# Moving the router weights into the `square` scratch buffer with an earlier load, and relocating the scratch and table regions this displaces

A Trainium2 kernel in raw Bass, reviewed for correctness before it was run.

## The reference

~~~python
import math
import jax, jax.numpy as jnp
from jax import lax
import numpy as np
D_MODEL = 1024
BATCH = 1
SEQ = 512
DEPTH = 1
D_MIX = D_MODEL
ATT_WIDTH = D_MIX // 2
HGRN_WIDTH = D_MIX - ATT_WIDTH
ATT_HEADS = 4
ATT_VDIM = ATT_WIDTH // ATT_HEADS
ATT_QKDIM = ATT_VDIM // 2
HGRN_HEADS = 4
HGRN_VDIM = HGRN_WIDTH // HGRN_HEADS
HGRN_EXPAND = 128
HGRN_FDIM = HGRN_HEADS * HGRN_EXPAND
N_GROUPS = 4
EXPERTS_PER_GROUP = 8
TOP_K = 2
D_EXPERT = 512
ROPE_THETA = 10000.0
NORM_EPS = 1e-6
SUBLN_EPS = 1e-5
Q_BLOCK = 128
CHUNK = 64
IN_COLS = 3 * ATT_WIDTH + 3 * HGRN_FDIM + 2 * HGRN_WIDTH
kernel_name = 'hymba_diffattn_hgrn2_hmoe_encoder'
def rmsnorm(x, g, eps=NORM_EPS):
    xf = x.astype(jnp.float32)
    y = xf * lax.rsqrt(jnp.mean(xf * xf, axis=-1, keepdims=True) + eps)
    return (y * g.astype(jnp.float32)).astype(x.dtype)
def rope_tables(seq, dim):
    inv = ROPE_THETA ** (-jnp.arange(0, dim, 2, dtype=jnp.float32) / dim)
    ang = jnp.arange(seq, dtype=jnp.float32)[:, None] * inv[None, :]
    return jnp.cos(ang), jnp.sin(ang)
def apply_rope(x, cos, sin):
    half = x.shape[-1] // 2
    xf = x.astype(jnp.float32)
    x1, x2 = xf[..., :half], xf[..., half:]
    c = cos[None, :, None, None, :]
    s = sin[None, :, None, None, :]
    return jnp.concatenate([x1 * c - x2 * s, x1 * s + x2 * c], axis=-1).astype(x.dtype)
def diff_attention(qa, ka, va, lam_p, subln_g, lambda_init):
    B, T = qa.shape[0], qa.shape[1]
    q = qa.reshape(B, T, ATT_HEADS, 2, ATT_QKDIM)
    k = ka.reshape(B, T, ATT_HEADS, 2, ATT_QKDIM)
    v = va.reshape(B, T, ATT_HEADS, ATT_VDIM)
    cos, sin = rope_tables(T, ATT_QKDIM)
    q = apply_rope(q, cos, sin)
    k = apply_rope(k, cos, sin)
    lp = lam_p.astype(jnp.float32)
    lam = jnp.exp(jnp.sum(lp[0] * lp[1])) - jnp.exp(jnp.sum(lp[2] * lp[3])) + lambda_init
    scale = ATT_QKDIM ** -0.5
    nb = T // Q_BLOCK
    qb = q.reshape(B, nb, Q_BLOCK, ATT_HEADS, 2, ATT_QKDIM).transpose(1, 0, 2, 3, 4, 5)
    def block(qblk):
        s = jnp.einsum('bqhcd,bkhcd->bhcqk', qblk, k,
                       preferred_element_type=jnp.float32) * scale
        p = jax.nn.softmax(s, axis=-1)
        a = p[:, :, 0] - lam * p[:, :, 1]
        return jnp.einsum('bhqk,bkhv->bqhv', a.astype(v.dtype), v)
    o = lax.map(block, qb)
    o = o.transpose(1, 0, 2, 3, 4).reshape(B, T, ATT_HEADS, ATT_VDIM)
    o = rmsnorm(o, subln_g, SUBLN_EPS) * (1.0 - lambda_init)
    return o.reshape(B, T, ATT_WIDTH)
def gla_chunk_scan(q, k, v, logf):
    B, T, H, K = q.shape
    V = v.shape[-1]
    nc = T // CHUNK
    def to_chunks(a):
        a = a.astype(jnp.float32)
        return a.reshape(B, nc, CHUNK, H, a.shape[-1]).transpose(1, 0, 3, 2, 4)
    mask = jnp.tril(jnp.ones((CHUNK, CHUNK), dtype=bool))
    def step(S, xs):
        qc, kc, vc, gc = xs
        b = jnp.cumsum(gc, axis=2)
        o_inter = jnp.einsum('bhtk,bhkv->bhtv', qc * jnp.exp(b), S)
        diff = b[:, :, :, None, :] - b[:, :, None, :, :]
        decay = jnp.exp(jnp.where(mask[:, :, None], diff, -jnp.inf))
        A = jnp.einsum('bhtk,bhsk,bhtsk->bhts', qc, kc, decay)
        o = o_inter + jnp.einsum('bhts,bhsv->bhtv', A, vc)
        b_last = b[:, :, -1:, :]
        S = jnp.exp(b_last[:, :, 0, :])[..., None] * S + jnp.einsum(
            'bhsk,bhsv->bhkv', kc * jnp.exp(b_last - b), vc)
        return S, o
    S0 = jnp.zeros((B, H, K, V), jnp.float32)
    xs = (to_chunks(q), to_chunks(k), to_chunks(v), to_chunks(logf))
    _, o = lax.scan(step, S0, xs)
    return o.transpose(1, 0, 3, 2, 4).reshape(B, T, H, V)
def hgrn2_bidir(hq, hf_f, hf_b, hi, hg, lb_logits, layer_idx, gnorm_g):
    B, T = hq.shape[0], hq.shape[1]
    lb = jnp.cumsum(jax.nn.softmax(lb_logits.astype(jnp.float32), axis=1), axis=1)[:, layer_idx]
    q = jax.nn.silu(hq.astype(jnp.float32)).reshape(B, T, HGRN_HEADS, HGRN_EXPAND)
    v = hi.reshape(B, T, HGRN_HEADS, HGRN_VDIM)
    def gates(z, lbd):
        z = z.astype(jnp.float32)
        f = lbd + (1.0 - lbd) * jax.nn.sigmoid(z)
        k = (1.0 - lbd) * jax.nn.sigmoid(-z)
        shp = (B, T, HGRN_HEADS, HGRN_EXPAND)
        return k.reshape(shp), jnp.log(f).reshape(shp)
    k_f, g_f = gates(hf_f, lb[0])
    k_b, g_b = gates(hf_b, lb[1])
    o_f = gla_chunk_scan(q, k_f, v, g_f)
    flip = lambda a: jnp.flip(a, axis=1)
    o_b = flip(gla_chunk_scan(flip(q), flip(k_b), flip(v), flip(g_b)))
    o = (o_f + o_b).astype(hi.dtype)
    gate = jax.nn.silu(hg.reshape(B, T, HGRN_HEADS, HGRN_VDIM))
    o = rmsnorm(o, gnorm_g) * gate
    return o.reshape(B, T, HGRN_WIDTH)
def hier_moe(h, w_gr, b_gr, w_er, b_er, w_gate, w_up, w_down):
    B, T, D = h.shape
    xt = h.reshape(B * T, D)
    g_prob = jax.nn.softmax(jnp.dot(xt, w_gr).astype(jnp.float32) + b_gr.astype(jnp.float32), axis=-1)
    p_top, g_top = lax.top_k(g_prob, 1)
    p_g, g_idx = p_top[:, 0], g_top[:, 0]
    e_logits = jnp.einsum('nd,gde->nge', xt, w_er).astype(jnp.float32) + b_er.astype(jnp.float32)
    e_sel = jnp.take_along_axis(e_logits, g_idx[:, None, None], axis=1)[:, 0]
    e_prob = jax.nn.softmax(e_sel, axis=-1)
    top_w, top_i = lax.top_k(e_prob, TOP_K)
    top_w = top_w / jnp.sum(top_w, axis=-1, keepdims=True)
    w_e = jnp.sum(jax.nn.one_hot(top_i, EXPERTS_PER_GROUP, dtype=jnp.float32) * top_w[..., None], axis=1)
    combine = (jax.nn.one_hot(g_idx, N_GROUPS, dtype=jnp.float32)[:, :, None]
               * w_e[:, None, :] * p_g[:, None, None]).astype(xt.dtype)
    y = jnp.zeros_like(xt)
    for gi in range(N_GROUPS):
        a = jnp.einsum('nd,edf->nef', xt, w_gate[gi])
        u = jnp.einsum('nd,edf->nef', xt, w_up[gi])
        hid = jax.nn.silu(a) * u * combine[:, gi, :, None]
        y = y + jnp.einsum('nef,efd->nd', hid, w_down[gi])
    return y.reshape(B, T, D)
def setup_inputs(seed: int = 0) -> dict:
    key = jax.random.key(seed)
    ks = jax.random.split(key, 20)
    f32 = jnp.float32
    nrm = lambda k, shp, s: jax.random.normal(k, shp, f32) * s
    L, D, G, E, F = DEPTH, D_MODEL, N_GROUPS, EXPERTS_PER_GROUP, D_EXPERT
    return {
        'x': nrm(ks[0], (BATCH, SEQ, D), 1.0),
        'w_in': nrm(ks[1], (L, D, IN_COLS), D ** -0.5),
        'w_out': nrm(ks[2], (L, D_MIX, D), D_MIX ** -0.5),
        'g_mix': 1.0 + nrm(ks[3], (L, D), 0.02),
        'lam_params': nrm(ks[4], (L, 4, ATT_QKDIM), 0.1),
        'subln_g': 1.0 + nrm(ks[5], (L, ATT_VDIM), 0.02),
        'hgrn_gnorm_g': 1.0 + nrm(ks[6], (L, HGRN_VDIM), 0.02),
        'hgrn_lb': nrm(ks[7], (2, L + 1, HGRN_FDIM), 0.1),
        'g_ffn': 1.0 + nrm(ks[8], (L, D), 0.02),
        'w_gr': nrm(ks[9], (L, D, G), D ** -0.5),
        'b_gr': nrm(ks[10], (L, G), 0.01),
        'w_er': nrm(ks[11], (L, G, D, E), D ** -0.5),
        'b_er': nrm(ks[12], (L, G, E), 0.01),
        'w_gate': nrm(ks[13], (L, G, E, D, F), D ** -0.5),
        'w_up': nrm(ks[14], (L, G, E, D, F), D ** -0.5),
        'w_down': nrm(ks[15], (L, G, E, F, D), F ** -0.5),
        'g_final': 1.0 + nrm(ks[16], (D,), 0.02),
    }
def reference(x, w_in, w_out, g_mix, lam_params, subln_g, hgrn_gnorm_g, hgrn_lb, g_ffn,
              w_gr, b_gr, w_er, b_er, w_gate, w_up, w_down, g_final):
    widths = [ATT_WIDTH, ATT_WIDTH, ATT_WIDTH, HGRN_FDIM, HGRN_FDIM, HGRN_FDIM, HGRN_WIDTH, HGRN_WIDTH]
    splits = [int(s) for s in np.cumsum(widths)[:-1]]
    h_res = x
    for l in range(DEPTH):
        h = rmsnorm(h_res, g_mix[l])
        proj = jnp.dot(h, w_in[l])
        qa, ka, va, hq, hf_f, hf_b, hi, hg = jnp.split(proj, splits, axis=-1)
        lambda_init = 0.8 - 0.6 * math.exp(-0.3 * l)
        att = diff_attention(qa, ka, va, lam_params[l], subln_g[l], lambda_init)
        rec = hgrn2_bidir(hq, hf_f, hf_b, hi, hg, hgrn_lb, l, hgrn_gnorm_g[l])
        mix = jnp.dot(jnp.concatenate([att, rec], axis=-1), w_out[l])
        h_res = h_res + mix
        h_res = h_res + hier_moe(rmsnorm(h_res, g_ffn[l]), w_gr[l], b_gr[l], w_er[l], b_er[l],
                                 w_gate[l], w_up[l], w_down[l])
    return rmsnorm(h_res, g_final)
_drawn_inputs = setup_inputs
def setup_inputs(seed=0):
    import zlib
    import numpy as np
    out = dict(_drawn_inputs(seed))
    spreads = {}
    factors = {'lam_params': 91.472,
     'subln_g': 8.564,
     'hgrn_gnorm_g': 12.247,
     'hgrn_lb': 6.718,
     'b_gr': 24.059,
     'b_er': 19.931,
     'g_final': 23.401,
     'g_ffn': 5.352}
    for name, (base, spread) in spreads.items():
        noise = np.random.default_rng([zlib.crc32(name.encode()), seed]).standard_normal(out[name].shape)
        drawn = base * np.exp(spread * noise) if base else spread * noise
        out[name] = __import__('jax').numpy.asarray(drawn.astype(out[name].dtype))
    for name, factor in factors.items():
        out[name] = (out[name] * factor).astype(out[name].dtype)
    return out
~~~

## The kernel before

This version passed the check below.

Parts that the change does not touch are left out, as marked.

~~~python
from contextlib import ExitStack
import concourse.bass as bass
import numpy as np
from concourse import mybir
ALU = mybir.AluOpType
ACT = mybir.ActivationFunctionType
F32 = mybir.dt.float32
F32R = mybir.dt.float32r
I32 = mybir.dt.int32
X = mybir.AxisListType.X
P = 128
T = 512
D = 1024
NT = T // P
NK = D // P
H = 4
HD = 128
QD = 64
SLICES = 8
NG, NE, NX = 4, 8, 32
F = 512
NF = F // P
CAP = 64
MAXB = (2 * T - NX) // CAP + NX + 1
PREF = 2
TABW = MAXB + PREF
LEVELS = (64, 32, 16, 8, 4, 2)
NOPAIR = 1 << 20
SCALE = float(QD) ** -0.5
LAMBDA_INIT = 0.2
NEG = -3.0e38
def small_constants():
# ... lines 33 to 40 left out
    named = {
# ... lines 42 to 46 left out
        "ropes": np.concatenate([-sin, sin], -1).transpose(1, 0, 2).reshape(P, -1),
        "key4": every(np.arange(NG, 0, -1)),
        "key8": every(np.arange(NE, 0, -1)),
        "base": every(CAP * np.arange(NX)),
        "thr": every(CAP * np.arange(1, T // CAP)),
# ... lines 52 to 81 left out
def encoder_block(nc, a, out):
    const_at = small_constants()[1]
    scratch_h = nc.dram_tensor("normed_rows", [T, D], F32, kind="Internal").ap()
    scratch_y = nc.dram_tensor("pair_rows", [2 * T, D], F32, kind="Internal").ap()
# ... lines 86 to 93 left out
    with ctx:
        KB = 1024
        base = (nc.sbuf_base + 31) // 32 * 32
        end = nc.sbuf_usable_end - base
        def region(start, stop):
            cursor = [start]
            def place(name, shape, dt=F32):
# ... lines 101 to 105 left out
            return place
        x_sb = region(0, 16 * KB)("x_sb", [NT, D])
        mixer_x = region(0, 16 * KB)
        decay = mixer_x("decay", [2, 8, P])
        ke = mixer_x("ke", [2, 7, P])
        hT = region(16 * KB, 32 * KB)("hT", [NK, T])
        WE = 3 * NK * F
        ring_at = region(32 * KB, 128 * KB)
        ring = [ring_at(f"ring{p}", [WE]) for p in range(2)]
        front0 = region(32 * KB, 80 * KB)
        sums_sb = front0("sums_sb", [2, 8, P], F32R)
        picks_sb = front0("picks_sb", [2, 8, P])
# ... lines 118 to 123 left out
        state = front0("state", [P])
        sums_raw = region(32 * KB, 40 * KB)("sums_raw", [2, 8, P])
        front1 = region(80 * KB, 128 * KB)
        w_sb = front1("w_sb", [NK * SLICES * P])
        qk = front1("qk", [NT, 2 * HD])
        vq = front1("vq", [NT, 2 * HD])
        ig = front1("ig", [NT, 2 * HD])
        lng = front1("lng", [NT, 2, P])
        lng_lo = region(124 * KB, 128 * KB)("lng_lo", [NT, 2, P], F32R)
        x_part = region(80 * KB + 4 * NK * SLICES * P, 128 * KB)("x_part", [NT - 1, D])
        y_pairs = region(32 * KB, 64 * KB)("y_pairs", [NT, 2, D])
        keep = region(128 * KB, end)
        cst = keep("cst", [sum(n for _, n in const_at.values())])
        counters = keep("counters", [2, P], F32R)
        g_ffn = keep("g_ffn_sb", [D])
        g_fin = keep("g_fin_sb", [D])
        cols = keep("cols", [NK + 2])
        lam = keep("lam", [8])
        stat = keep("stat", [64])
        br = keep("br", [NG + NX])
        tab_token = keep("tab_token", [TABW, 1], I32)
        tab_pair = keep("tab_pair", [TABW, 1], I32)
        tab_weight = keep("tab_weight", [TABW, 1])
        eid = keep("eid", [MAXB - NX + 1], I32)
        idx_g = keep("idx_g", [2, 1], I32)
        idx_s = keep("idx_s", [2, 1], I32)
        wslot = keep("wslot", [2, 1])
        done_flag = keep("done_flag", [8])
        shared = 128 * KB + sum(
            (4 * n + 31) // 32 * 32 for n in
            (sum(n for _, n in const_at.values()), 2 * P, D, D, NK + 2, 8, 64, NG + NX, TABW, TABW, TABW,
             MAXB - NX + 1, 2, 2, 2, 8))
        front2 = region(shared, end)
        catT = front2("catT", [2 * H, T])
        qe = front2("qe", [3, 8, P])
        x2_pad = front2("x2_pad", [KB])
        lb1 = x2_pad[:, :].rearrange("p (d n) -> p d n", d=2)
        sg = front2("sg", [NT, 4, P])
        lb = front2("lb", [2, H * HD])
        oa = front2("oa", [NT, P])
        oh = front2("oh", [NT, P])
        square = front2("square", [D])
        junk = square[:, 576:704]
        turn = square[:, 704:960].rearrange("p (m f) -> p m f", m=4)
        dec = front2("dec", [8])
        lng_hi = front2("lng_hi", [NT, 2, P], F32R)
        va_now = front2("va_now", [NT, P])
        hi_now = front2("hi_now", [NT, P])
        gate_now = front2("gate_now", [NT, P])
        route_at = region(shared + 32 * KB, end)
        x2 = region(shared + 16 * KB, shared + 32 * KB)("x2", [NT, D])
        moe = region(shared, shared + 32 * KB)
        xg = [moe(f"xg{p}", [D]) for p in range(2)]
        xT = [moe(f"xT{p}", [NK, CAP]) for p in range(2)]
        sl = [moe(f"sl{p}", [F]) for p in range(2)]
        hid = [moe(f"hid{p}", [F]) for p in range(2)]
        hidT = [moe(f"hidT{p}", [NF, CAP]) for p in range(2)]
        ysb = [moe(f"ysb{p}", [D]) for p in range(2)]
        wr = region(shared, shared + 16 * KB)
        logit = route_at("logit", [NT, NG + NX])
        r_a = route_at("r_a", [NT * NX])
        r_b = route_at("r_b", [NT * NX])
        r_c = route_at("r_c", [NT * NX])
        po = route_at("po", [2, NT, NX])
        member = route_at("member", [NT, NX], F32R)
        slot = route_at("slot", [NT, NX])
        wide = route_at("wide", [512])
        scan = [route_at(f"scan{n}", [16 + NX]) for n in range(2)]
        table_at = region(shared + 4 * KB, shared + 16 * KB)
        in_place = table_at("in_place", [2 * NT, P])
        values = table_at("values", [2 * NT, 3, TABW])
        lgT = route_at("lgT", [NT, P])
        rs = route_at("rs", [96])
        ps = ctx.enter_context(nc.psum_tensor("ps", [P, 8, 512], F32))
        def cc(name):
            o, n = const_at[name]
            return cst[:, o:o + n]
        ident, before, ones = cc("ident"), cc("before"), cc("ones")
        router = wr("router", [NK, NG + NX])
        extra_gate = region(16 * KB, 32 * KB)("extra_gate", [NK * F])
        extra_rest = region(shared + 32 * KB, end)("extra_rest", [2 * NK * F])
        def sem(name):
            return ctx.enter_context(nc.semaphore(name))
        first_in = sem("first_in")
        const_in = sem("const_in")
        x_in = [sem(f"x_in{j}") for j in range(NT)]
        x_again = sem("x_again")
        tables_in = sem("tables_in")
        w_landed = [sem(f"w_landed{n}") for n in range(2)]
        wout_in = [sem(f"wout_in{n}") for n in range(2)]
        router_in = sem("router_in")
        rows_out = sem("rows_out")
        gate_in = [sem(f"gate_in{p}") for p in range(2)]
        up_in = [sem(f"up_in{p}") for p in range(2)]
        down_in = [sem(f"down_in{p}") for p in range(2)]
        extra_in = [sem(f"extra_in{n}") for n in range(3)]
        gathered = [sem(f"gathered{p}") for p in range(2)]
        scattered = [sem(f"scattered{p}") for p in range(2)]
        y_in = [sem(f"y_in{j}") for j in range(NT)]
        stored = sem("stored")
        prep = sem("prep")
        lb_exp = sem("lb_exp")
        x_sq = sem("x_sq")
        x_rstd = sem("x_rstd")
        x_normed = sem("x_normed")
        x_turned = sem("x_turned")
        hT_ready = sem("hT_ready")
        head_done = sem("head_done")
        projected = sem("projected")
        p0_left = sem("p0_left")
        p1_left = sem("p1_left")
        roped = sem("roped")
        raised = sem("raised")
        gated = sem("gated")
        silued = sem("silued")
        logged = sem("logged")
        split = sem("split")
        taken = sem("taken")
        turned_ps = sem("turned_ps")
        turned_sb = sem("turned_sb")
        scored = sem("scored")
# ... lines 245 to 273 left out
        residual = sem("residual")
        f_sq = sem("f_sq")
        f_rstd = sem("f_rstd")
        f_normed = sem("f_normed")
# ... lines 278 to 310 left out
        N_FIRST, N_CONST = 2, 9
        FIRST = P + 8
        STEPS = 8
        chunk_of = lambda i: i if i < NT else 2 * NT - 1 - i
        s_before = lambda i: i - (i > NT - 1)
        LAST = (NT - 1, 2 * NT - 1)
        PARTS = (2, 2, 2, 2, 1, 1, 1, 1, 1, 1, 0, 0, 2)
        parts_of = [range(sum(PARTS[:s]), sum(PARTS[:s + 1])) for s in range(len(PARTS))]
        LAST_PARTS = (0, 2, 2, 2, 1, 1, 1, 1, 1, 1, 1, 1, 2)
        last_parts_of = [range(sum(LAST_PARTS[:s]), sum(LAST_PARTS[:s + 1])) for s in range(len(PARTS))]
        last_pieces_of = [[u // 2 for u in r if u % 2] for r in last_parts_of]
        EARLY = [k for k in range(2 * H) if k % H < H - 1]
        LATE = [k for k in range(2 * H) if k % H == H - 1]
        BEGUN = range(2, 6)
# ... lines 325 to 327 left out
        gates_of = gates_of[:-2] + [gates_of[-2] + gates_of[-1]]
        turns_of = [[q for q in p if q < NT] for p in pieces_of]
        @block.sync
        def _(sp):
            def load_x(j):
                sp.dma_start(x_sb[:, j, :], x_tiles[:, j, :]).then_inc(x_in[j], 16)
            load_x(0)
            sp.dma_start(cst[:, 0:FIRST], a["c_small"][:, 0:FIRST]).then_inc(first_in, 16)
            sp.dma_start(cols[:, 0:NK], a["g_mix"][0].rearrange("(k p) -> p k", p=P),
                         allow_slow_non_contiguous=True).then_inc(first_in, 16)
            def load_head(h, n):
                for k in range(NK):
                    at = (2 * k + n) * 4 * P
                    sp.dma_start(w_sb[:, at:at + 4 * P].rearrange("p (s c) -> p s c", s=4),
                                 w_in[k, :, 4 * n:4 * n + 4, h, :]).then_inc(w_landed[n], 16)
            load_head(0, 0)
            for j in range(1, NT):
                load_x(j)
            sp.dma_start(cst[:, FIRST:], a["c_small"][:, FIRST:]).then_inc(const_in, 16)
            sp.dma_start(cols[:, NK:NK + 1], a["subln_g"][0].rearrange("(p o) -> p o", o=1),
                         allow_slow_non_contiguous=True).then_inc(const_in, 16)
            sp.dma_start(cols[:, NK + 1:NK + 2], a["hgrn_gnorm_g"][0].rearrange("(p o) -> p o", o=1),
                         allow_slow_non_contiguous=True).then_inc(const_in, 16)
            sp.dma_start(square[:, 0:4 * QD], a["lam_params"].rearrange("l a b -> l (a b)").to_broadcast([P, 4 * QD])).then_inc(const_in, 16)
            for d in range(2):
                for r, to in ((0, lb[:, d, :]), (1, lb1[:, d, :])):
                    sp.dma_start(to, a["hgrn_lb"][d, r:r + 1, :].to_broadcast([P, H * HD])).then_inc(const_in, 16)
            sp.dma_start(br[:, 0:NG], a["b_gr"].to_broadcast([P, NG])).then_inc(const_in, 16)
            load_head(0, 1)
            for d in range(2):
                sp.dma_start(sums_raw[:, d, :, :], a["c_sums"][d]).then_inc(tables_in, 16)
                sp.dma_start(picks_sb[:, d, :, :], a["c_picks"][d]).then_inc(tables_in, 16)
            sp.dma_start(br[:, NG:], a["b_er"].rearrange("l g e -> l (g e)").to_broadcast([P, NX])).then_inc(tables_in, 16)
            sp.dma_start(g_ffn[:, :], a["g_ffn"].to_broadcast([P, D])).then_inc(tables_in, 16)
            sp.dma_start(g_fin[:, :], a["g_final"].rearrange("(o n) -> o n", o=1).to_broadcast([P, D])).then_inc(tables_in, 16)
            with sp.Fori(1, H) as h:
                for n in range(2):
                    sp.wait_ge(projected, h * 8 - 4 + 4 * n)
                    load_head(h, n)
            sp.wait_ge(projected, H * 8)
            for k in EARLY + LATE:
                sp.dma_start(w_sb[:, k * D:(k + 1) * D], w_out[:, k, :]).then_inc(wout_in[k in LATE], 16)
            sp.wait_ge(turned_ps, 5 * H - 3)
            sp.wait_ge(taken, 3 * H)
            for j in range(NT):
                sp.dma_start(part_x(j), x_tiles[:, j, :]).then_inc(x_again, 16)
            sp.wait_ge(head_done, H)
            sp.wait_ge(cat_a, H)
            def load_in(q, e, half):
                at = half * (NK // 2) * F
                sp.dma_start(ring[q][:, at:at + NK // 2 * F], w_gate[e][:, at:at + NK // 2 * F]).then_inc(gate_in[q], 16)
                sp.dma_start(ring[q][:, NK * F + at:NK * F + at + NK // 2 * F],
                             w_up[e][:, at:at + NK // 2 * F]).then_inc(up_in[q], 16)
            def load_down(q, e):
                sp.dma_start(ring[q][:, 2 * NK * F:], w_down[e]).then_inc(down_in[q], 16)
            for half in range(2):
                load_in(0, 0, half)
            load_down(0, 0)
            sp.wait_ge(mixed, 2 * NT)
            sp.dma_start(router[:, :, 0:NG], a["w_gr"][0].rearrange("(k p) g -> p k g", p=P)).then_inc(router_in, 16)
            for g in range(NG):
                sp.dma_start(router[:, :, NG + g * NE:NG + (g + 1) * NE],
                             a["w_er"][0, g].rearrange("(k p) e -> p k e", p=P)).then_inc(router_in, 16)
            for half in range(2):
                load_in(1, 1, half)
            sp.wait_ge(residual, NT)
            load_down(1, 1)
            for j in range(NT):
                sp.wait_ge(f_normed, j + 1)
                sp.dma_start(scratch_h[j * P:(j + 1) * P, :], x2[:, j, :]).then_inc(rows_out, 16)
            sp.wait_ge(logitsT_ps, NT)
            sp.dma_start(extra_gate[:, :], w_gate[2]).then_inc(extra_in[0], 16)
            sp.wait_ge(routed, 1)
            for p in range(2):
                sp.wait_ge(gathered[p], 16)
            sp.dma_start(extra_rest[:, 0:NK * F], w_up[2]).then_inc(extra_in[1], 16)
            sp.dma_start(extra_rest[:, NK * F:], w_down[2]).then_inc(extra_in[2], 16)
            def refill(q, e, done):
                sp.wait_ge(gate_up_half, done)
                load_in(q, e, 0)
                sp.wait_ge(gate_up, done)
                load_in(q, e, 1)
                sp.wait_ge(down_done, done)
                load_down(q, e)
            refill(0, 3, 1)
            refill(1, 4, 2)
            with sp.Fori(2, NX // 2 - 1) as t:
                refill(0, 2 * t + 1, 2 * t)
                refill(1, 2 * t + 2, 2 * t + 1)
            refill(0, NX - 1, NX - 2)
            more = sp.value_load(eid[0:1, MAXB - NX:MAXB - NX + 1], min_val=0, max_val=MAXB - NX)
            with sp.Fori(NX // 2, MAXB // 2) as t:
                for p in range(2):
                    with sp.If(2 * t + (p - NX) < more):
                        e = sp.value_load(eid[0:1, bass.ds(2 * t + (p - NX), 1)], min_val=0, max_val=NX - 1)
                        refill(1 - p, e, 2 * t + p - 1)
            sp.wait_ge(all_scattered, 1)
            pair_tiles = scratch_y.rearrange("(j p c) d -> p j c d", p=P, c=2)
            for j in range(NT):
                sp.dma_start(y_pairs[:, j, :, :], pair_tiles[:, j, :, :]).then_inc(y_in[j], 16)
            for j in range(NT):
                sp.wait_ge(l_out, j + 1)
                sp.dma_start(out_tiles[:, j, :], x_sb[:, j, :]).then_inc(stored, 16)
            sp.wait_ge(stored, NT * 16)
        @block.gpsimd
        def _(pool):
            def rsqrt(dst, src):
                return pool.tensor_tensor(dst, src, cc("power")[:, 0:dst.shape[-1]], ALU.pow)
            def rstd(h, squared, done, at, eps):
                total, mean, to = (stat[:, n + at:n + at + 4] for n in (12, 20, 28))
                wait_apart(pool, x_rstd, 2 * NT, (squared, h * NT + NT))
                pool.tensor_scalar(mean, total, 1.0 / HD, eps, ALU.mult, ALU.add).then_inc(done, 1)
# ... lines 440 to 442 left out
            for j in range(NT):
                pool.wait_ge(x_sq, j + 1)
                pool.tensor_scalar(stat[:, 4 + j:5 + j], stat[:, j:j + 1], 1.0 / D, 1e-6, ALU.mult, ALU.add).then_inc(x_rstd, 1)
                pool.wait_ge(x_rstd, 2 * j + 1)
                rsqrt(stat[:, 8 + j:9 + j], stat[:, 4 + j:5 + j]).then_inc(x_rstd, 1)
            def silu_piece(g, q):
                j = q - NT
# ... lines 450 to 485 left out
            for j in range(NT):
                pool.wait_ge(f_sq, j + 1)
                pool.tensor_scalar(stat[:, 40 + j:41 + j], stat[:, 36 + j:37 + j], 1.0 / D, 1e-6, ALU.mult, ALU.add).then_inc(f_rstd, 1)
                pool.wait_ge(f_rstd, 2 * j + 1)
                rsqrt(stat[:, 44 + j:45 + j], stat[:, 40 + j:41 + j]).then_inc(f_rstd, 1)
            pool.wait_ge(tabled, 3)
            pool.wait_ge(rows_out, NT * 16)
# ... lines 493 to 527 left out
            def last_rstd(j):
                pool.wait_ge(l_sq, j + 1)
                pool.tensor_scalar(stat[:, 52 + j:53 + j], stat[:, 48 + j:49 + j], 1.0 / D, 1e-6, ALU.mult, ALU.add).then_inc(l_rstd, 1)
                pool.wait_ge(l_rstd, 2 * j + 1)
                rsqrt(stat[:, 56 + j:57 + j], stat[:, 52 + j:53 + j]).then_inc(l_rstd, 1)
            for j in range(NT):
                pool.wait_ge(y_in[j], 16)
# ... lines 535 to 538 left out
        R = {}
        @block.vector
        def _(dve):
            nb = lambda j: square[:, 512 + 2 * j:514 + 2 * j]
            al = lambda j: square[:, 528 + 2 * j:530 + 2 * j]
            rl = lambda j: square[:, 544 + 2 * j:546 + 2 * j]
            mx = square[:, 560:562]
            ratio = square[:, 562:563]
            for j in range(NT):
                for n in range(2):
# ... lines 549 to 583 left out
            def head(h, ahead):
# ... lines 585 to 610 left out
                for i in range(STEPS):
# ... lines 612 to 623 left out
                    if i == 3:
                        dve.wait_ge(att_o, h * NT + NT)
                        dve.wait_ge(att_rstd, h * 2 + 2)
                        dve.tensor_tensor(oa[:, :, :], oa[:, :, :], stat[:, 28:32].unsqueeze(2).to_broadcast([P, NT, P]),
                                          ALU.mult).then_inc(att_norm, 1)
                    if i < STEPS - 1:
# ... lines 630 to 637 left out
                dve.wait_ge(rec_rstd, h * 2 + 2)
                dve.tensor_tensor(oh[:, :, :], oh[:, :, :], stat[:, 32:36].unsqueeze(2).to_broadcast([P, NT, P]),
                                  ALU.mult).then_inc(rec_norm, 1)
                leave_slot(NT + STEPS)
# ... lines 642 to 686 left out
            dve.tensor_tensor(square[:, 256:384].rearrange("p (a c) -> p a c", a=2), lp[:, :, 0, :], lp[:, :, 1, :],
                              ALU.mult).then_inc(prep, 1)
            dve.wait_ge(prep, 1)
            dve.tensor_reduce(lam[:, 0:2], square[:, 256:384].rearrange("p (a c) -> p a c", a=2), X, ALU.add).then_inc(prep, 1)
            dve.tensor_tensor(lb[:, :, :].rearrange("p a b -> p (a b)"), x2_pad[:, :],
                              lb[:, :, :].rearrange("p a b -> p (a b)"), ALU.subtract).then_inc(prep, 1)
            dve.wait_ge(lb_exp, 2)
            dve.tensor_scalar(lb[:, :, :], lb[:, :, :], 1.0, None, ALU.add).then_inc(prep, 1)
            dve.wait_ge(prep, 4)
            dve.reciprocal(lb[:, :, :], lb[:, :, :]).then_inc(prep, 1)
            dve.wait_ge(prep, 5)
            dve.tensor_scalar(lb[:, :, :], lb[:, :, :], -1.0, None, ALU.add).then_inc(prep, 1)
            dve.tensor_tensor(lam[:, 5:6], lam[:, 3:4], lam[:, 2:3], ALU.subtract).then_inc(prep, 1)
            dve.wait_ge(prep, 7)
            dve.tensor_scalar(lam[:, 4:5], lam[:, 5:6], -LAMBDA_INIT, None, ALU.add).then_inc(prep, 1)
            dve.tensor_scalar(cols[:, NK:NK + 1], cols[:, NK:NK + 1], 1.0 - LAMBDA_INIT, None, ALU.mult).then_inc(prep, 1)
            dve.wait_ge(prep, 9)
            for q in range(2, 2 * NT):
                leave_piece(0, q)
            dve.wait_ge(tables_in, 7 * 16)
            for n, matrix in enumerate((before, ones)):
                dve.tensor_copy(counters[:, n, :], matrix).then_inc(prep, 1)
            dve.tensor_copy(sums_sb[:, :, :, :], sums_raw[:, :, :, :]).then_inc(prep, 1)
            with dve.Fori(0, H - 1) as h:
                head(h, True)
# ... lines 712 to 732 left out
            step(dve.tensor_tensor(logit[:, :, :], ps[:, 1:2 * NT:2, 0:NG + NX],
                                   bt(br[:, :].unsqueeze(1), NT, NG + NX), ALU.add))
            lg = logit[:, :, 0:NG]
            le_ = logit[:, :, NG:]
            gd = r_a[:, 0:NT * NG].rearrange("p (j g) -> p j g", j=NT)
            go = r_b[:, 0:NT * NG].rearrange("p (j g) -> p j g", j=NT)
            gmax, kmax, psum_g, m1, m2 = (rs[:, n:n + NT] for n in (0, 4, 8, 12, 24))
            dlt, x12, w1 = (rs[:, n:n + NT] for n in (16, 20, 36))
            pg = rs[:, 28:36]
            step(dve.tensor_reduce(gmax, lg, X, ALU.max))
            step(dve.tensor_tensor(gd, lg, bt(t4(gmax), NT, NG), ALU.subtract), "gdiff")
            def first_of(dst, src, top, key, n):
                step(dve.tensor_tensor(dst, src, bt(t4(top), NT, n), ALU.is_ge))
                step(dve.tensor_tensor(dst, dst, bt(cc(key).unsqueeze(1), NT, n), ALU.mult))
                step(dve.tensor_reduce(kmax, dst, X, ALU.max))
                step(dve.tensor_tensor(dst, dst, bt(t4(kmax), NT, n), ALU.is_ge))
            first_of(go, lg, gmax, "key4", NG)
            by_group = slot[:, :, :].rearrange("p j (g e) -> p j g e", g=NG)
            every_e = go.unsqueeze(3).to_broadcast([P, NT, NG, NE])
            step(dve.tensor_tensor(by_group, le_.rearrange("p j (g e) -> p j g e", g=NG), every_e, ALU.mult))
            es = r_c[:, 0:NT * NE].rearrange("p (j e) -> p j e", j=NT)
            step(dve.tensor_reduce(es, by_group.rearrange("p j g e -> p j e g"), X, ALU.add))
            step(dve.tensor_reduce(m1, es, X, ALU.max))
            o1 = r_b[:, 32:32 + NT * NE].rearrange("p (j e) -> p j e", j=NT)
            o2 = r_b[:, 64:64 + NT * NE].rearrange("p (j e) -> p j e", j=NT)
            first_of(o1, es, m1, "key8", NE)
            step(dve.scalar_tensor_tensor(es, o1, NEG, es, ALU.mult, ALU.add))
            step(dve.tensor_reduce(m2, es, X, ALU.max))
            first_of(o2, es, m2, "key8", NE)
            step(dve.tensor_tensor(dlt, m2, m1, ALU.subtract), "ediff")
            for c, o in ((0, o1), (1, o2)):
                step(dve.tensor_tensor(po[:, c, :, :].rearrange("p j (g e) -> p j g e", g=NG),
                                       o.unsqueeze(2).to_broadcast([P, NT, NG, NE]), every_e, ALU.mult))
            step(dve.tensor_tensor(member[:, :, :], po[:, 0, :, :], po[:, 1, :, :], ALU.add), "member")
            dve.wait_ge(route_exp, 2)
# ... lines 768 to 841 left out
            def last_norm(j):
                dve.wait_ge(l_rstd, 2 * j + 2)
                dve.scalar_tensor_tensor(x_sb[:, j, :], x_sb[:, j, :], stat[:, 56 + j:57 + j], g_fin[:, :],
                                         ALU.mult, ALU.mult).then_inc(l_out, 1)
            for j in range(NT):
                dve.wait_ge(paired, j + 1)
                dve.tensor_tensor(x_sb[:, j, :], x_sb[:, j, :], y_pairs[:, j, 0, :], ALU.add).then_inc(summed, 1)
                if j:
                    last_norm(j - 1)
            last_norm(NT - 1)
        @block.scalar
        def _(act):
            for j in range(NT):
                act.wait_ge(x_in[j], 16)
                if j:
                    act.wait_ge(x_sq, j)
                act.activation(catT[:, 0:2, :].rearrange("p a b -> p (a b)"), x_sb[:, j, :], ACT.Square,
                               accum_out=stat[:, j:j + 1]).then_inc(x_sq, 1)
                act.wait_ge(x_rstd, 2 * j + 2)
                act.activation(x_sb[:, j, :], x_sb[:, j, :], ACT.Copy, scale=stat[:, 8 + j:9 + j]).then_inc(x_normed, 1)
            def leave_piece(g, q):
                n, j = q // NT, q % NT
# ... lines 864 to 884 left out
            def head(h, ahead):
# ... lines 886 to 888 left out
                def nb(j, m):
                    return square[:, 512 + 2 * j + m:513 + 2 * j + m]
                def al(j, m):
                    return square[:, 528 + 2 * j + m:529 + 2 * j + m]
                for j in range(NT):
                    act.wait_ge(att_steps, h * 5 * NT + 5 * j + 2)
                    if j >= 2:
                        act.wait_ge(probsT_ps, h * NT + j - 1)
                    for m in range(2):
                        act.activation(probs[:, j % 2, m, :], ps[:, 2 + m, :], ACT.Exp,
                                       bias=nb(j, m), scale=SCALE,
                                       accum_out=al(j, m)).then_inc(att_exp, 1)
                    if j == 0:
                        for n in range(2, 5):
# ... lines 903 to 918 left out
                def squares(o, c, at, squared):
                    act.activation(junk[:, :], o[:, c, :], ACT.Square, accum_out=stat[:, at + c:at + c + 1]).then_inc(squared, 1)
                def rec_squares(i):
                    act.wait_ge(chunk_o, h * STEPS + i + 1)
# ... lines 923 to 940 left out
                    act.wait_ge(kend_ps, h * STEPS + i + 1)
                    if i >= 2:
                        act.wait_ge(chunk_ps, h * STEPS + i - 1)
                    act.activation(kend[:, i % 2, :], ps[:, 6, 0:P], ACT.Copy).then_inc(kend_left, 1)
                    leave_slot(NT + i)
                rec_squares(STEPS - 2)
                at = (lambda o: slice(h + o, h + o + 1)) if isinstance(h, int) else (lambda o: bass.ds(h + o, 1))
                act.wait_ge(head_turned, h * 2 + 1)
                act.activation(catT[:, at(0), :].rearrange("p a t -> p (a t)"), ps[:, 6, :], ACT.Copy,
                               scale=cols[:, NK:NK + 1]).then_inc(cat_a, 1)
                rec_squares(STEPS - 1)
                if ahead:
                    leave_turn(h + 1, 0)
                    leave_turn(h + 1, 1)
                leave_slot(NT + STEPS)
                act.wait_ge(head_turned, h * 2 + 2)
                act.activation(catT[:, at(H), :].rearrange("p a t -> p (a t)"), ps[:, 7, :], ACT.Copy,
                               scale=cols[:, NK + 1:NK + 2]).then_inc(head_done, 1)
            leave_piece(0, 0)
            leave_piece(0, 1)
            act.wait_ge(prep, 3)
            act.activation(lam[:, 2:4], lam[:, 0:2], ACT.Exp).then_inc(lb_exp, 1)
            act.activation(lb[:, :, :], lb[:, :, :], ACT.Exp).then_inc(lb_exp, 1)
            for q in range(2, 2 * NT):
                leave_piece(0, q)
            leave_turn(0, 0)
            leave_turn(0, 1)
            with act.Fori(0, H - 1) as h:
                head(h, True)
            head(H - 1, False)
            def leave_normed(j):
                for n in range(2):
                    act.wait_ge(f_turned, 2 * j + n + 1)
                    act.activation(hT[:, 4 * n:4 * n + 4, j * P:(j + 1) * P],
                                   ps[:, 2 * j + n, :].rearrange("p (k t) -> p k t", k=4), ACT.Copy).then_inc(f_turned_sb, 1)
            def leave_logits(j):
                act.wait_ge(logitsT_ps, j + 1)
                act.activation(lgT[0:NG + NX, j, :], ps[0:NG + NX, 2 * j, 0:P], ACT.Copy).then_inc(logitsT_sb, 1)
            for j in range(NT):
                act.wait_ge(residual, j + 1)
                if j:
                    act.wait_ge(f_sq, j)
                act.activation(square[:, :], x_sb[:, j, :], ACT.Square, accum_out=stat[:, 36 + j:37 + j]).then_inc(f_sq, 1)
                if j:
                    leave_normed(j - 1)
                if j >= 2:
                    leave_logits(j - 2)
            leave_logits(NT - 2)
            leave_normed(NT - 1)
            leave_logits(NT - 1)
            act.wait_ge(route, R["gdiff"])
            act.activation(r_a[:, 0:NT * NG], r_a[:, 0:NT * NG], ACT.Exp).then_inc(route_exp, 1)
            act.wait_ge(route, R["ediff"])
            act.activation(rs[:, 20:24], rs[:, 16:20], ACT.Exp).then_inc(route_exp, 1)
            def leave_xT(b, p):
                act.wait_ge(xT_ps, b + 1)
                act.activation(xT[p][:, :, :].rearrange("p k s -> p (k s)"), ps[:, p, :], ACT.Copy).then_inc(xT_sb, 1)
            def expert(t, p, first):
                b = 2 * t + p
                act.wait_ge(gate_up, b + 1)
                act.activation(sl[p][CAP:P, :], ps[0:CAP, 2 + p, :], ACT.Silu).then_inc(silu_done, 1)
                leave_xT(b + 1, 1 - p)
                act.wait_ge(hidT_ps, b + 1)
                act.activation(hidT[p][:, :, :].rearrange("p k s -> p (k s)"), ps[:, 4 + p, 0:NF * CAP], ACT.Copy).then_inc(hidT_sb, 1)
                act.wait_ge(down_done, b + 1)
                if not first:
                    act.wait_ge(scattered[p], 16 * t)
                act.activation(ysb[p][0:CAP, 0:F], ps[0:CAP, 6 + p, :], ACT.Copy).then_inc(y_lo, 1)
            leave_xT(0, 0)
            for p in range(2):
                expert(0, p, True)
            with act.Fori(1, NX // 2) as t:
                for p in range(2):
                    expert(t, p, False)
            more = act.value_load(eid[0:1, MAXB - NX:MAXB - NX + 1], min_val=0, max_val=MAXB - NX)
            with act.Fori(NX // 2, MAXB // 2) as t:
                for p in range(2):
                    with act.If(2 * t + (p - NX) < more):
                        expert(t, p, False)
            for j in range(NT):
                act.wait_ge(summed, j + 1)
                if j:
                    act.wait_ge(l_sq, j)
                act.activation(ring[1][:, 0:D], x_sb[:, j, :], ACT.Square, accum_out=stat[:, 48 + j:49 + j]).then_inc(l_sq, 1)
        @block.tensor
        def _(pe):
            def turn_x(j):
# ... lines 1028 to 1030 left out
                for n in range(2):
                    for k in range(4):
                        at = (4 * n + k) * P
                        ins = pe.transpose(ps[:, 2 * j + n, k * P:(k + 1) * P], x_sb[:, j, at:at + P], ident)
                    ins.then_inc(x_turned, 1)
            def part(g, u):
# ... lines 1037 to 1070 left out
            def head(h, ahead):
# ... lines 1072 to 1123 left out
                def decay_sums(i):
# ... lines 1125 to 1127 left out
                    else:
                        pe.wait_ge(att_exp, h * 2 * NT + 2 * NT)
                        pe.wait_ge(split, h + 1)
                        pe.wait_ge(prep, 12)
                    for n in range(2):
                        for lower, part_of in enumerate((lng_hi, lng_lo)):
# ... lines 1134 to 1137 left out
                def chunk(i):
# ... lines 1139 to 1148 left out
                    if i % NT:
                        pe.matmul(ps[:, 7, 0:P], qe[:, i % 3, 0, :], state[:, :], start=True, stop=False)
                    ins = pe.matmul(ps[:, 7, 0:P], pairs_sb[:, i % 2, :], hi_now[:, c, :], start=i % NT == 0, stop=True)
                    if i not in LAST:
# ... lines 1153 to 1156 left out
                for i in range(STEPS):
# ... lines 1158 to 1169 left out
                    for n in range(8):
                        left = ke[:, i % 2, n, :] if n < 6 else kT
                        right = qe[:, i % 3, n + 1, :] if n < 7 else qT
                        to = ps[:, 4 + n // 4, (n % 4) * P:(n % 4 + 1) * P]
                        ins = pe.matmul(to, left, right, start=True, stop=True)
# ... lines 1175 to 1216 left out
            def logits(j):
                pe.wait_ge(f_turned_sb, 2 * j + 2)
                for k in range(NK):
                    ins = pe.matmul(ps[0:NG + NX, 2 * j, 0:P], router[:, k, :], hT[:, k, j * P:(j + 1) * P],
                                    start=k == 0, stop=k == NK - 1)
                ins.then_inc(logitsT_ps, 1)
            def turn_logits(j):
                pe.wait_ge(logitsT_sb, j + 1)
                pe.transpose(ps[:, 2 * j + 1, 0:NG + NX], lgT[0:NG + NX, j, :], ident[0:NG + NX, 0:NG + NX]).then_inc(logits_ps, 1)
            for j in range(NT):
                pe.wait_ge(f_normed, j + 1)
# ... lines 1228 to 1232 left out
                if j == 1:
                    pe.wait_ge(router_in, (1 + NG) * 16)
                if j:
                    logits(j - 1)
# ... lines 1237 to 1304 left out
_INS = ["x", "w_in", "w_out", "g_mix", "lam_params", "subln_g", "hgrn_gnorm_g", "hgrn_lb", "g_ffn",
        "w_gr", "b_gr", "w_er", "b_er", "w_gate", "w_up", "w_down", "g_final"]
def kernel(**inputs):
# ... lines 1308 to 1314 left out
    aps = {n: nc.dram_tensor(f"in_{n}", a.shape, mybir.dt.from_np(a.dtype), kind="ExternalInput").ap()
           for n, a in arrays.items()}
    out = nc.dram_tensor("out_0", (1, T, D), F32, kind="ExternalOutput").ap()
# ... lines 1318 to 1321 left out
~~~

## The change

The router weights used to wait for the output projection, because their buffer lay over `catT`. The change puts them in the first 288 words of `square`, which are free once the lambda parameters have been reduced, so the five loads can be queued during the mixer. The ffn norm's discarded squares move from `square` to the mixer's `qe` buffer, so that the weights stay intact until the logits are computed. With the old router slot gone, the routing tables start at the beginning of the shared region.

~~~diff
--- before.py
+++ after.py
@@ -178,9 +178,8 @@
         sl = [moe(f"sl{p}", [F]) for p in range(2)]
         hid = [moe(f"hid{p}", [F]) for p in range(2)]
         hidT = [moe(f"hidT{p}", [NF, CAP]) for p in range(2)]
         ysb = [moe(f"ysb{p}", [D]) for p in range(2)]
-        wr = region(shared, shared + 16 * KB)
         logit = route_at("logit", [NT, NG + NX])
         r_a = route_at("r_a", [NT * NX])
         r_b = route_at("r_b", [NT * NX])
         r_c = route_at("r_c", [NT * NX])
@@ -188,9 +187,9 @@
         member = route_at("member", [NT, NX], F32R)
         slot = route_at("slot", [NT, NX])
         wide = route_at("wide", [512])
         scan = [route_at(f"scan{n}", [16 + NX]) for n in range(2)]
-        table_at = region(shared + 4 * KB, shared + 16 * KB)
+        table_at = region(shared, shared + 16 * KB)
         in_place = table_at("in_place", [2 * NT, P])
         values = table_at("values", [2 * NT, 3, TABW])
         lgT = route_at("lgT", [NT, P])
         rs = route_at("rs", [96])
@@ -198,9 +197,9 @@
         def cc(name):
             o, n = const_at[name]
             return cst[:, o:o + n]
         ident, before, ones = cc("ident"), cc("before"), cc("ones")
-        router = wr("router", [NK, NG + NX])
+        router = square[:, 0:NK * (NG + NX)].rearrange("p (k n) -> p k n", k=NK)
         extra_gate = region(16 * KB, 32 * KB)("extra_gate", [NK * F])
         extra_rest = region(shared + 32 * KB, end)("extra_rest", [2 * NK * F])
         def sem(name):
             return ctx.enter_context(nc.semaphore(name))
@@ -366,8 +365,13 @@
                     load_head(h, n)
             sp.wait_ge(projected, H * 8)
             for k in EARLY + LATE:
                 sp.dma_start(w_sb[:, k * D:(k + 1) * D], w_out[:, k, :]).then_inc(wout_in[k in LATE], 16)
+            sp.wait_ge(prep, 12)
+            sp.dma_start(router[:, :, 0:NG], a["w_gr"][0].rearrange("(k p) g -> p k g", p=P)).then_inc(router_in, 16)
+            for g in range(NG):
+                sp.dma_start(router[:, :, NG + g * NE:NG + (g + 1) * NE],
+                             a["w_er"][0, g].rearrange("(k p) e -> p k e", p=P)).then_inc(router_in, 16)
             sp.wait_ge(turned_ps, 5 * H - 3)
             sp.wait_ge(taken, 3 * H)
             for j in range(NT):
                 sp.dma_start(part_x(j), x_tiles[:, j, :]).then_inc(x_again, 16)
@@ -383,12 +387,8 @@
             for half in range(2):
                 load_in(0, 0, half)
             load_down(0, 0)
             sp.wait_ge(mixed, 2 * NT)
-            sp.dma_start(router[:, :, 0:NG], a["w_gr"][0].rearrange("(k p) g -> p k g", p=P)).then_inc(router_in, 16)
-            for g in range(NG):
-                sp.dma_start(router[:, :, NG + g * NE:NG + (g + 1) * NE],
-                             a["w_er"][0, g].rearrange("(k p) e -> p k e", p=P)).then_inc(router_in, 16)
             for half in range(2):
                 load_in(1, 1, half)
             sp.wait_ge(residual, NT)
             load_down(1, 1)
@@ -979,9 +979,9 @@
             for j in range(NT):
                 act.wait_ge(residual, j + 1)
                 if j:
                     act.wait_ge(f_sq, j)
-                act.activation(square[:, :], x_sb[:, j, :], ACT.Square, accum_out=stat[:, 36 + j:37 + j]).then_inc(f_sq, 1)
+                act.activation(qe[:, 0, :, :].rearrange("p a b -> p (a b)"), x_sb[:, j, :], ACT.Square, accum_out=stat[:, 36 + j:37 + j]).then_inc(f_sq, 1)
                 if j:
                     leave_normed(j - 1)
                 if j >= 2:
                     leave_logits(j - 2)
~~~

## The check

The check is the build for the chip, then a run in the instruction-level simulator with its race detector on. The run must end, and the outputs must be finite and agree with the reference within bounds. The ways it can end:

A. it passes
B. a data race: two accesses to the same memory (SBUF, PSUM or DRAM) that nothing orders, a PSUM bank conflict among them
C. a semaphore race: a wait that different increments can meet, or an increment or clear that is not ordered with a wait and can change what the wait sees
D. deadlock or hang: instructions wait on each other for ever, whether the build finds the cycle, the simulator stops, or the run times out
E. NaN or inf turns up in an output or on the way
F. wrong values: finite, but they differ from the reference by more than the check allows
G. a read of memory that was never written or still holds another tile's data, or an access out of bounds
H. the build refuses the kernel: no space, an operand or instruction that the hardware rules do not allow, or a check of the builder such as low-precision accumulation
I. the chip stops the program with an error

## The review, before the run

**Router weights in `square`.** `NK * (NG + NX)` is 8·36 = 288 words.
- The visible uses of `square` during the heads start at word 512: the softmax columns at 512–562, `junk` at 576–703 and `turn` at 704–959. None overlaps words 0–287.
- The earlier users are the lambda parameters (0–255) and their product (256–383). DVE reads them in the operations that raise `prep` to 1 and 2.
- The new `sp.wait_ge(prep, 12)` lies after both. The visible increments are nine, then two for `counters` and one for `sums_sb`, so 12 is reached. PE already waits for the same value.
- `router_in` still receives five increments of 16, and PE waits for `(1 + NG) * 16` = 80. These are safe.
- Queue order on sync cannot deadlock, because `prep` reaches 12 before the DVE head loop begins.

**Routing tables.** `in_place` is 4 KiB and `values` is 8·3·50·4 = 4800 bytes, so they end below `shared + 9 KiB`. They lay over `catT` before and still do, and the projection has finished reading `catT` by then. `in_place` now lies over `xg0` instead of `xg1`. The pool waits for `tabled` at 3 before the visible start of expert work, which should cover the gathers. The omitted lines leave a small doubt.

**Ffn square scratch (least trust).** The activation now writes `qe[:, 0, :, :]`, 8·128 words, which is 4 KiB. The addresses work out as follows:
- `catT` takes 8·512·4 = 16 KiB from `shared`.
- `qe` therefore starts at `shared + 16 KiB` and holds 12 KiB.
- `x2_pad` holds the last 4 KiB, up to `shared + 32 KiB`.
- `x2 = region(shared + 16 * KB, shared + 32 * KB)("x2", [NT, D])` occupies exactly the same 16 KiB.

So `qe[:, 0, :, :]` is byte for byte `x2[:, 0, :]`, the first tile of normalised rows. `qe` is dead as a mixer buffer, but its bytes are live in this phase.

The scalar engine makes four trips, and each writes that one tile. The trip for `j = 0` is harmless, because its sum precedes the reciprocal root and the writing of row tile 0. The trip for `j = 1` waits only for `residual` at 2 and `f_sq` at 1. Meanwhile `f_sq` at 1 releases the pool's `f_rstd`, then the normalised write of `x2[:, 0, :]`, then `f_normed`. That releases the PE transposes and this DMA:

`sp.dma_start(scratch_h[j * P:(j + 1) * P, :], x2[:, j, :])`

The scalar write at `j = 1` comes before `leave_normed(0)`, so it does not wait for PE's reads of tile 0. Even if DVE normalised tile 0 before raising `residual` to 2, those PE reads would remain unordered against it.

At `j = 2` and `j = 3` the waits in `leave_normed` cover the transposes, but nothing on the scalar engine waits for `rows_out`. The DMA's read of tile 0 is unordered against those writes as well. The scalar program is shown and has no such wait.

The old target, all of `square`, did not overlap `x2`, so the earlier version was clean here. The values would also suffer: tile 0 in the logits or in `scratch_h` could become squares of a later residual tile. The race detector should object first.

**Other checks.** The scalar write and the later DVE write are both F32 in SBUF, and the 8·128 view flattens to 1024, matching its input. No uninitialised read arises. No PSUM bank changes. Semaphore totals are unchanged, since `f_sq` still gets one increment per tile.

Chances: A 3%, B 90%, C 1%, D 1%, E 0.5%, F 3%, G 1%, H 0.5%, I 0%.

Forecast: B.

## The result

The version failed with a data race.

~~~text
RaceCondition: Single-core race (core 0)
WRITE(x2_102) without proper synchronization with prior op WRITE(qe_90) which is Activation instruction #288, but this WRITE is only synchronized with Activation instructions through #287.
Prior Instruction I-2400 : ACT Activation wait:S[f_sq]>=1 out=[dt.float32@qe_90_set:[[3072, 128], [1, 1024]], dt.float32@stat_79_set+37:[[64, 128], [1, 1]]] in=[dt.float32@x_sb_49_set+1024:[[4096, 128], [1, 1024]], 0, 1, 0] func=ActivationFunctionType.Square  update:S[f_sq]++1
Current Instruction I-1643 : DVE TensorScalarPtr wait:S[f_rstd]>=2 out=[dt.float32@x2_102_set:[[4096, 128], [1, 1024]]] in=[dt.float32@x_sb_49_set:[[4096, 128], [1, 1024]], dt.float32@stat_79_set+44:[[64, 128], [1, 1]], dt.float32@g_ffn_sb_75_set:[[1024, 128], [1, 1024]]] op0=AluOpType.mult reverse0=False op1=AluOpType.mult reverse1=False apply_transpose=False is_tensor_scalar_addr=False is_scalar_tensor_tensor=True is_tensor_tensor_scan=False negate_second_output=False  update:S[f_normed]++1
~~~

## The repair

A later version passed the same check. Against the failing version:

~~~diff
--- before.py
+++ after.py
@@ -161,21 +161,20 @@
         sg = front2("sg", [NT, 4, P])
         lb = front2("lb", [2, H * HD])
         oa = front2("oa", [NT, P])
         oh = front2("oh", [NT, P])
         square = front2("square", [D])
         junk = square[:, 576:704]
         turn = square[:, 704:960].rearrange("p (m f) -> p m f", m=4)
         dec = front2("dec", [8])
         lng_hi = front2("lng_hi", [NT, 2, P], F32R)
-        va_now = front2("va_now", [NT, P])
-        hi_now = front2("hi_now", [NT, P])
-        gate_now = front2("gate_now", [NT, P])
+        now = front2("now", [3, NT, P])
+        va_now, hi_now, gate_now = (now[:, n, :, :] for n in range(3))
         route_at = region(shared + 32 * KB, end)
         x2 = region(shared + 16 * KB, shared + 32 * KB)("x2", [NT, D])
         moe = region(shared, shared + 32 * KB)
         xg = [moe(f"xg{p}", [D]) for p in range(2)]
         xT = [moe(f"xT{p}", [NK, CAP]) for p in range(2)]
         sl = [moe(f"sl{p}", [F]) for p in range(2)]
         hid = [moe(f"hid{p}", [F]) for p in range(2)]
         hidT = [moe(f"hidT{p}", [NF, CAP]) for p in range(2)]
         ysb = [moe(f"ysb{p}", [D]) for p in range(2)]
@@ -974,19 +973,19 @@
                     act.activation(hT[:, 4 * n:4 * n + 4, j * P:(j + 1) * P],
                                    ps[:, 2 * j + n, :].rearrange("p (k t) -> p k t", k=4), ACT.Copy).then_inc(f_turned_sb, 1)
             def leave_logits(j):
                 act.wait_ge(logitsT_ps, j + 1)
                 act.activation(lgT[0:NG + NX, j, :], ps[0:NG + NX, 2 * j, 0:P], ACT.Copy).then_inc(logitsT_sb, 1)
             for j in range(NT):
                 act.wait_ge(residual, j + 1)
                 if j:
                     act.wait_ge(f_sq, j)
-                act.activation(qe[:, 0, :, :].rearrange("p a b -> p (a b)"), x_sb[:, j, :], ACT.Square, accum_out=stat[:, 36 + j:37 + j]).then_inc(f_sq, 1)
+                act.activation(now[:, 0:2, :, :].rearrange("p a b c -> p (a b c)"), x_sb[:, j, :], ACT.Square, accum_out=stat[:, 36 + j:37 + j]).then_inc(f_sq, 1)
                 if j:
                     leave_normed(j - 1)
                 if j >= 2:
                     leave_logits(j - 2)
             leave_logits(NT - 2)
             leave_normed(NT - 1)
             leave_logits(NT - 1)
             act.wait_ge(route, R["gdiff"])
             act.activation(r_a[:, 0:NT * NG], r_a[:, 0:NT * NG], ACT.Exp).then_inc(route_exp, 1)
~~~

## Which parts matter

Each of these was run through the same check:

- only the part of the repair at lines 170 to 172 (from `va_now = front2("va_now", [NT, P])`) of the failing version: failed with a data race, as before

## Why

The fault is the new destination of the ffn norm's discarded squares:

`act.activation(qe[:, 0, :, :].rearrange("p a b -> p (a b)"), x_sb[:, j, :], ACT.Square, accum_out=stat[:, 36 + j:37 + j]).then_inc(f_sq, 1)`

Its bytes are already owned in this phase. In `front2`, `catT` takes 16 KiB from `shared`. `qe` (3·8·128 words, 12 KiB) and `x2_pad` (4 KiB) follow, and end at `shared + 32 KiB`. `x2` is declared over exactly that range: `x2 = region(shared + 16 * KB, shared + 32 * KB)("x2", [NT, D])`. So `qe[:, 0]` is tile 0 of `x2`, `qe[:, 1]` is tile 1, `qe[:, 2]` is tile 2 and `x2_pad` is tile 3. No part of `qe` would have been free.

**The reported pair.** The ACT instruction reads `x_sb_49_set+1024` and accumulates to `stat_79_set+37`, which makes it trip `j = 1`. The DVE instruction reads `x_sb` at offset 0 and `stat_79_set+44`, and waits for `S[f_rstd]>=2`. It is the normalisation of row tile 0.

Both depend on the square of `j = 0`:
- ACT's trip 1 waits for `residual` at 2 and `f_sq` at 1.
- DVE's write comes through the pool, which waits for `f_sq` at 1 and then raises `f_rstd` twice.

Once `residual` has reached 2, `f_sq` at 1 releases ACT while the pool still has two operations to do. DVE's chain therefore covers ACT only up to an instruction before this one, "through #287". Nothing makes this DVE write wait for #288, nor #288 for this DVE write, yet both write the same 4 KiB.

**Other collisions on the same tile.** The tool stopped at this pair, so these come from the code, not from a run. Trip 1's write is unordered with PE's reads of tile 0. The writes of trips 2 and 3 come after `leave_normed(0)`, hence after those reads, but they are unordered with the DMA to `scratch_h`. That DMA also stands behind `sp.wait_ge(residual, NT)`, while trip 2 needs only `residual` at 3. Squares could well lie in tile 0 when the DMA reads it.

**The repair.** The line that cures the race is the one that sends the squares to `now[:, 0:2, :, :]`. In the packing used above, `now` covers `shared + 56 KiB + 32 B` to `shared + 62 KiB + 32 B`. That lies clear of:
- `x2`, which ends at 32 KiB;
- the `route_at` buffers, about 9 KiB from 32 KiB;
- the router weights in `square`, at 48 to 52 KiB.

`extra_rest` does cover it, but its loads wait for `routed`. The squares thus have bytes that no other engine is seen to use in that phase, and the repaired version passed. This is a cure, not a way to quiet the checker.

The lines at 170 to 172 move no storage. They join three 2 KiB tensors into one, so that a single operand can name the 4 KiB needed. Alone they still failed with a data race. The redirected line cannot stand without them, because it names `now`; it was not run alone.

The router's move into `square`, its earlier load and the table move all remain in the repaired version, so they did not cause the failure.

**Not settled.** DVE's lines that raise `residual` and normalise tile 0 are left out; the message, which names the ACT write as the prior one, shows that `residual` had reached 2 before tile 0 was normalised, but not the rest of that order. No run shows whether the failing version would also have given wrong values.

## On a chip

Yes, probably: the Trainium skill's architecture overview says the engines run in parallel, synchronise only through semaphores, and that unsynchronised access to the same memory is a real hazard. From the code, the squares of trips 2 and 3 can replace normalised tile 0 before the DMA copies it to `scratch_h`, giving finite but wrong rows for the first 128 tokens. This was not run on a chip.

## The review in hindsight

The forecast was right, and the step that decided it was summing the `front2` sizes: "`qe[:, 0, :, :]` is byte for byte `x2[:, 0, :]`". The review also picked out trip `j = 1` and saw that its waits, `residual` at 2 and `f_sq` at 1, do not order it with the work on tile 0.

It put the weight on PE's reads and on the DMA, and named DVE's write in the chain without resting the forecast on it. The tool objected first to that write. The pool's half of its chain was printed: `f_rstd` comes from two pool operations released by the `j = 0` square, so that half does not include the next square. DVE's own wait, `S[f_rstd]>=2`, is seen only in the tool message.

One step was incomplete. "That releases the PE transposes and this DMA" leaves out `sp.wait_ge(residual, NT)`, which stands before the DMA in sync's program. `f_normed` alone does not release the DMA. The delay makes an overwrite by trip 2 more likely, so the conclusion stands.

## What to carry to other kernels

When scratch output is sent to a buffer whose own use is over, work out its byte range and list every other tensor declared over those bytes in the phase where the write happens. A dead name does not mean dead memory. A result that nobody reads still needs bytes that no unordered access touches, because its write can race with live data. Then follow each loop trip separately: the first trip may be harmless while the second starts beside a consumer of the first.
